# A change to a kernel

A Trainium2 kernel in Tile for eight cores. Each change is traced through the code before it is run; then its result is given, and at the end why.

## The inputs

From the reference program:

~~~python
D_MODEL = 1024
BATCH = 1
SEQ = 1024
DEPTH = 1
D_RNN = D_MODEL
RG_HEADS = 4
RG_BLOCK = D_RNN // RG_HEADS
RG_C = 8.0
CONV4_WIDTH = 4
D_CONV = D_MODEL
CONV3_WIDTH = 3
D_FF = ((8 * D_MODEL + 3 * 256 - 1) // (3 * 256)) * 256
PLE_DIM = 256
EPS = 1e-6
IN_SPLITS = (D_RNN, D_RNN, D_CONV, D_CONV, D_CONV, D_MODEL, D_MODEL)
W_IN = sum(IN_SPLITS)
IN_OFFSETS = tuple(int(v) for v in np.cumsum(IN_SPLITS)[:-1])
kernel_name = "hybrid_rglru_shortconv_block"
_drawn_inputs = setup_float32
def setup_float32(seed: int = 0) -> dict:
    key = jax.random.key(0)
    ks = jax.random.split(key, 20)
    def nrm(k, shape, fan_in):
        return jax.random.normal(k, shape, jnp.float32) * (fan_in ** -0.5)
    def gain(k, shape):
        return 1.0 + 0.05 * jax.random.normal(k, shape, jnp.float32)
    def bias(k, shape):
        return 0.02 * jax.random.normal(k, shape, jnp.float32)
    x = jax.random.normal(ks[0], (BATCH, SEQ, D_MODEL), jnp.float32)
    p = jax.random.normal(ks[1], (DEPTH, BATCH, SEQ, PLE_DIM), jnp.float32)
    g_mix = gain(ks[2], (DEPTH, D_MODEL))
    w_in = nrm(ks[3], (DEPTH, D_MODEL, W_IN), D_MODEL)
    conv4_w = nrm(ks[4], (DEPTH, CONV4_WIDTH, D_RNN), CONV4_WIDTH)
    conv4_b = bias(ks[5], (DEPTH, D_RNN))
    w_rg_r = nrm(ks[6], (DEPTH, RG_HEADS, RG_BLOCK, RG_BLOCK), RG_BLOCK)
    b_rg_r = bias(ks[7], (DEPTH, RG_HEADS, RG_BLOCK))
    w_rg_i = nrm(ks[8], (DEPTH, RG_HEADS, RG_BLOCK, RG_BLOCK), RG_BLOCK)
    b_rg_i = bias(ks[9], (DEPTH, RG_HEADS, RG_BLOCK))
    a_c = jax.random.uniform(ks[10], (DEPTH, D_RNN), jnp.float32, minval=0.9, maxval=0.999)
    a0 = a_c ** (1.0 / RG_C)
    lru_lambda = jnp.log(a0) - jnp.log1p(-a0)
    conv3_w = nrm(ks[11], (DEPTH, CONV3_WIDTH, D_CONV), CONV3_WIDTH)
    w_out = nrm(ks[12], (DEPTH, D_MODEL, D_MODEL), D_MODEL)
    g_ffn = gain(ks[13], (DEPTH, D_MODEL))
    w_gate_up = nrm(ks[14], (DEPTH, D_MODEL, 2 * D_FF), D_MODEL)
    w_down = nrm(ks[15], (DEPTH, D_FF, D_MODEL), D_FF)
    g_ple = gain(ks[16], (DEPTH, D_MODEL))
    w_ple_gate = nrm(ks[17], (DEPTH, D_MODEL, D_MODEL), D_MODEL)
    w_ple = nrm(ks[18], (DEPTH, PLE_DIM, D_MODEL), PLE_DIM)
    g_final = gain(ks[19], (D_MODEL,))
    return {"x": x, "p": p, "g_mix": g_mix, "w_in": w_in, "conv4_w": conv4_w,
            "conv4_b": conv4_b, "w_rg_r": w_rg_r, "b_rg_r": b_rg_r, "w_rg_i": w_rg_i,
            "b_rg_i": b_rg_i, "lru_lambda": lru_lambda, "conv3_w": conv3_w, "w_out": w_out,
            "g_ffn": g_ffn, "w_gate_up": w_gate_up, "w_down": w_down, "g_ple": g_ple,
            "w_ple_gate": w_ple_gate, "w_ple": w_ple, "g_final": g_final}
def setup_float32(seed=0):
    import zlib
    import numpy as np
    out = dict(_drawn_inputs(seed))
    spreads = {}
    factors = {'b_rg_r': 62.554, 'b_rg_i': 38.711, 'g_ple': 7.587}
    for name, (base, spread) in spreads.items():
        noise = np.random.default_rng([zlib.crc32(name.encode()), seed]).standard_normal(out[name].shape)
        drawn = base * np.exp(spread * noise) if base else spread * noise
        out[name] = __import__('jax').numpy.asarray(drawn.astype(out[name].dtype))
    for name, factor in factors.items():
        out[name] = (out[name] * factor).astype(out[name].dtype)
    return out
def setup_inputs():
    return {k: jnp.asarray(v).astype(jnp.bfloat16) for k, v in setup_float32(0).items()}
~~~

## The kernel

This version passes the check below.

~~~python
from contextlib import ExitStack
from concourse import mybir, bass
from concourse.masks import make_identity
from concourse.libnrt import PhysicalAddress, get_dma_mask_from_physical, logical_to_physical_core_id
from concourse.replica_groups import get_hbm_peer
BF = mybir.dt.bfloat16
F32 = mybir.dt.float32
ALU = mybir.AluOpType
ACT = mybir.ActivationFunctionType
ET = mybir.EngineType
EPS = 1e-6
GROUPS = [list(range(8))]
HALF = 512
TOK = 64
FFH = 1408
CHUNKS = ((0, 512), (512, 512), (1024, 384))
def input_shard_spec():
    own = ("core_a", "core_b", "hbm")
    return {
        "w_rg_r": (None, None, None, "hbm"),
        "w_rg_i": (None, None, None, "hbm"),
        "b_rg_r": (None, ("core_a", "core_b"), "hbm"),
        "b_rg_i": (None, ("core_a", "core_b"), "hbm"),
        "lru_lambda": (None, own),
        "w_down": (None, "hbm", None),
        "conv3_w": (None, None, own),
        "conv4_w": (None, None, own),
        "conv4_b": (None, own),
    }
def kernel(tc, ins, outs):
    nc = tc.nc
    pe, act, dve, pool, sp = nc.tensor, nc.scalar, nc.vector, nc.gpsimd, nc.sync
    pid = sp.partition_id()
    par = pid % 2
    oth = (pid // 2) * 2 + (pid + 1) % 2
    with ExitStack() as es:
        cpool = es.enter_context(tc.sbuf_pool(name="const", bufs=1))
        wpool = es.enter_context(tc.sbuf_pool(name="wts", bufs=1))
        spool = es.enter_context(tc.sbuf_pool(name="stream", bufs=2))
        psum = es.enter_context(tc.psum_pool(name="psum", bufs=1))
        es.enter_context(tc.manual_schedule(engines={ET.PE, ET.Activation, ET.SP, ET.DVE, ET.Pool}))
        def mm_tile(name):
            return psum.tile([128, 512], F32, name=name, tag="mm", bufs=4)
        def aux_tile(name):
            return psum.tile([128, 512], F32, name=name, tag="aux", bufs=2)
        def tp_f32(name):
            return psum.tile([128, 512], F32, name=name, tag="tp", bufs=2)
        def tp_tile(name, shape):
            return psum.tile(shape, BF, name=name, tag="tp", bufs=2)
        rowsA = cpool.tile([32, 128], BF, name="rowsA")
        dve.memset(rowsA[:], 0.0)
        rowsG = cpool.tile([8, 128], BF, name="rowsG")
        rowsC = cpool.tile([16, 128], BF, name="rowsC")
        dve.memset(rowsC[:], 0.0)
        expo = cpool.tile([128, 2], F32, name="expo")
        dve.memset(expo[:], -0.5)
        mone = cpool.tile([128, 1], F32, name="mone")
        dve.memset(mone[:], -1.0)
        ident = cpool.tile([128, 128], BF, name="ident")
        make_identity(nc, ident[:])
        pairs = {}
        for kf in (1, 4):
            pairs[kf] = cpool.tile([128, 128], F32, name=f"pair{kf}")
            dve.memset(pairs[kf][:], 0.0)
            for a in range(2):
                for b in range(2):
                    dve.tensor_scalar(pairs[kf][a * 64:(a + 1) * 64, b * 64:(b + 1) * 64],
                                      ident[a * 64:(a + 1) * 64, a * 64:(a + 1) * 64], kf / 1024, None, op0=ALU.mult)
        sel = []
        for a in range(2):
            sel.append(cpool.tile([128, 128], F32, name=f"sel{a}"))
            dve.memset(sel[a][:], 0.0)
            dve.tensor_copy(sel[a][:, a * 64:(a + 1) * 64], pairs[1][:, 0:64])
        wout = wpool.tile([128, 8, 1024], BF, name="wout")
        wgu = wpool.tile([128, 8, 2 * FFH], BF, name="wgu")
        wd = wpool.tile([128, 11, 1024], BF, name="wd")
        wpg = wpool.tile([128, 8, 1024], BF, name="wpg")
        wpl = wpool.tile([128, 2, 1024], BF, name="wpl")
        ppool = es.enter_context(ExitStack())
        p1 = ppool.enter_context(tc.sbuf_pool(name="p1", bufs=1))
        queue = []
        def ld(out, in_, limit=896 * 1024, after=None):
            q = sp.dma_start(out=out, in_=in_)
            ahead = 0
            for other, size in reversed(queue):
                if ahead + size > limit:
                    tc.add_manual_dep(
                        q.ins, other.ins.name,
                        mybir.DependencyInfo(mybir.DependencyClass.Sync, mybir.DependencyReason.DATA),
                        reason="bound the loads in flight")
                    break
                ahead += size
            if after is not None:
                tc.add_manual_dep(
                    q.ins, after.ins.name,
                    mybir.DependencyInfo(mybir.DependencyClass.Sync, mybir.DependencyReason.DATA),
                    reason="let a broadcast go first")
            size = 2
            for n in out.shape:
                size *= n
            queue.append((q, size))
        x_ap = ins["x"][0]
        xt = p1.tile([128, 1024], BF, name="xt")
        for s in range(2):
            ld(xt[s * TOK:(s + 1) * TOK, :], x_ap[bass.ds(pid * TOK + s * HALF, TOK), :])
        act.dma_start(out=rowsG[:], in_=ins["g_mix"][0].rearrange("(k p) -> k p", p=128))
        act.dma_start(out=rowsA[8:9, :], in_=ins["lru_lambda"][:, :])
        pool.dma_start(out=rowsA[9:13, :], in_=ins["conv4_w"][0])
        pool.dma_start(out=rowsA[13:14, :], in_=ins["conv4_b"][:, :])
        pool.dma_start(out=rowsA[14:17, :], in_=ins["conv3_w"][0])
        pool.dma_start(out=rowsA[17:18, :], in_=ins["b_rg_r"][0])
        pool.dma_start(out=rowsA[18:19, :], in_=ins["b_rg_i"][0])
        win = {}
        w_in = ins["w_in"][0].rearrange("(k p) c -> p k c", p=128)
        def load_win(name, blk, idx, after=None):
            win[name] = p1.tile([128, 8, 128], BF, name="win_" + name)
            ld(win[name][:], w_in[:, :, bass.ds(idx * 128 + blk * 1024, 128)], after=after)
        xs = []
        def load_xs(s):
            t = cpool.tile([128, 512], BF, name=f"xs{s}")
            for c in range(2):
                ld(t[c * 64:(c + 1) * 64, :],
                   x_ap[bass.ds(pid * TOK + s * HALF, TOK), c * 512:(c + 1) * 512])
            xs.append(t)
        load_win("Xw", 0, pid)
        load_win("C", 3, pid)
        xbuf = p1.tile([128, 3 + 1024], BF, name="xbuf")
        vbuf = p1.tile([128, 2 + 1024], BF, name="vbuf")
        for t, n in ((xbuf, 3), (vbuf, 2)):
            dve.memset(t[:, 0:n], 0.0)
        hzero = cpool.tile([128, 1], F32, name="hzero")
        dve.memset(hzero[:], 0.0)
        hprev = [hzero[:]]
        def ft(name):
            return p1.tile([128, 512], F32, name=name, tag="f", bufs=5)
        def bt(name):
            return p1.tile([128, 512], BF, name=name, tag="b", bufs=7)
        colsA = cpool.tile([128, 32], F32, name="colsA")
        colsC = cpool.tile([128, 16], F32, name="colsC")
        def columns(rows, cols, n):
            t = tp_tile("tpr", [128, n])
            pe.transpose(t[:], rows[:], ident[0:n, 0:n])
            dve.tensor_copy(cols[:], t[:])
        lam = colsA[:, 8:9]
        w4 = [colsA[:, 9 + i:10 + i] for i in range(4)]
        b4 = colsA[:, 13:14]
        w3 = [colsA[:, 14 + i:15 + i] for i in range(3)]
        hb = cpool.tile([128, 2], F32, name="hb")
        gcol = {"g_ffn": colsC[:, 0:8].rearrange("p (c j) -> p j c", c=2),
                "g_ple": colsC[:, 8:16].rearrange("p (c j) -> p j c", c=2)}
        lt = cpool.tile([128, 8], F32, name="lt")
        l2 = cpool.tile([128, 4], F32, name="l2")
        cc = cpool.tile([128, 2], F32, name="cc")
        def decay():
            act.activation(lt[:, 1:2], lam, ACT.Abs)
            act.activation(lt[:, 2:3], lt[:, 1:2], ACT.Exp, scale=-1.0)
            pool.tensor_scalar(lt[:, 3:4], lt[:, 2:3], 1.0, None, op0=ALU.add)
            act.activation(lt[:, 4:5], lt[:, 3:4], ACT.Ln)
            pool.tensor_scalar(lt[:, 5:6], lt[:, 3:4], -1.0, 1e-30, op0=ALU.add, op1=ALU.max)
            pool.tensor_tensor(lt[:, 6:7], lt[:, 5:6], mone[:], op=ALU.pow)
            pool.tensor_tensor(l2[:, 0:1], lt[:, 4:5], lt[:, 6:7], op=ALU.mult)
            pool.tensor_scalar(l2[:, 1:2], lt[:, 3:4], 1.0, None, op0=ALU.is_equal)
            pool.tensor_tensor(l2[:, 0:1], l2[:, 0:1], l2[:, 1:2], op=ALU.add)
            pool.tensor_tensor(l2[:, 2:3], l2[:, 0:1], lt[:, 2:3], op=ALU.mult)
            pool.tensor_scalar(l2[:, 3:4], lam, -1.0, 0.0, op0=ALU.mult, op1=ALU.max)
            pool.tensor_tensor(lt[:, 7:8], l2[:, 2:3], l2[:, 3:4], op=ALU.add)
            pool.tensor_scalar(cc[:, 0:1], lt[:, 7:8], -4.0, None, op0=ALU.mult)
            pool.tensor_scalar(cc[:, 1:2], lt[:, 7:8], 4.0, None, op0=ALU.mult)
        xT = [[p1.tile([128, 8, 4, TOK], BF, name=f"xT{h}{hf}") for hf in range(2)] for h in range(2)]
        xh = [[p1.tile([128, 4, TOK], BF, name=f"xh{h}{hf}") for hf in range(2)] for h in range(2)]
        def block(h, name, hfs=(0, 1), ps=None):
            ps = mm_tile("ps" + name) if ps is None else ps
            for hf in hfs:
                for k in range(4):
                    pe.matmul(ps[:], win[name][:, hf * 4 + k, :], xT[h][hf][:, :, k, :],
                              start=(hf == 0 and k == 0), stop=(hf == 1 and k == 3))
            return ps
        def conv4(h):
            lo = h * 512
            b = xbuf
            a0 = ft("cva")
            dve.tensor_scalar(a0[:], b[:, lo:lo + 512], w4[0], b4, op0=ALU.mult, op1=ALU.add)
            for j in range(1, 4):
                a1 = ft("cvb") if j < 3 else p1.tile([128, 512], BF, name="xc", tag="xc", bufs=2)
                dve.scalar_tensor_tensor(a1[:], b[:, lo + j:lo + j + 512], w4[j], a0[:], op0=ALU.mult, op1=ALU.add)
                a0 = a1
            return a0
        def entered(buffers, stream, sems=1):
            c = tc.collective(replica_groups=GROUPS, shared_outs=buffers, sems=sems, stream=stream)
            co = c.__enter__()
            return c, co, co.sems
        def pair_send(co, sem, *moves):
            for arm in tc.SwitchCoreId([ET.Pool], n=128):
                peer = get_hbm_peer(arm.pa)
                for out, in_ in moves:
                    co.remote_dma(out, in_, remote_sem=sem, pid=peer.peer_pid, routing_id=peer.peer_routing_id,
                                  dma_engine_mask=peer.peer_dma_mask)
            co.wait_inc(sem, 16 * len(moves), acquire=[out for out, _ in moves])
        hx = [cpool.tile([128, 2, 512], BF, name=f"hx{s}") for s in range(2)]
        sx = [cpool.tile([128, 2], F32, name=f"sx{s}") for s in range(2)]
        def hidden_moves(s):
            return [(t[s][:, 1, :] if t is hx else t[s][:, 1:2], t[s][:, 0, :] if t is hx else t[s][:, 0:1])
                    for t in (hx, sx)]
        mTs = {}
        scrap = cpool.tile([128, 1], F32, name="scrap")
        def preload(func):
            act.activation(scrap[:], hzero[:], func)
        def half(h, hook):
            lo = h * 512
            if h == 0:
                cx, co, rem, xco = first
            else:
                xco = p1.tile([128, 512], BF, name="xco", tag="xco", bufs=2)
                cx, co, (rem,) = entered([xco[:]], f"x{h}")
            if h == 0:
                ps, psC = block(h, "Xw", (0,)), block(h, "C", (0,))
                block(h, "Xw", (1,), ps)
            else:
                ps = block(h, "Xw")
            act.copy(xbuf[:, 3 + lo:3 + lo + 512], ps[:])
            xcw = conv4(h)
            hook("Xw0")
            pair_send(co, rem, (xco[:], xcw[:]))
            if h == 0:
                for hf in range(2):
                    co.wait_inc(sems0[3 + hf], share_n[1, hf], acquire=[xT[1][hf][:]])
            cx.__exit__(None, None, None)
            hook("Xw")
            psC = block(h, "C") if h else block(h, "C", (1,), psC)
            cC = bt("cC")
            act.copy(cC[:], psC[:])
            hook("C")
            psX = block(h, "X3")
            dve.tensor_tensor(vbuf[:, 2 + lo:2 + lo + 512], cC[:], psX[:], op=ALU.mult)
            s0 = p1.tile([128, 512], F32, name="s0", tag="s0", bufs=1)
            pool.tensor_scalar(s0[:], vbuf[:, lo:lo + 512], w3[0], None, op0=ALU.mult)
            s1 = p1.tile([128, 512], F32, name="s1", tag="s1", bufs=1)
            pool.tensor_scalar(s1[:], vbuf[:, lo + 1:lo + 513], w3[1], None, op0=ALU.mult)
            s2 = p1.tile([128, 512], F32, name="s2", tag="s2", bufs=1)
            pool.tensor_scalar(s2[:], vbuf[:, lo + 2:lo + 514], w3[2], None, op0=ALU.mult)
            pool.tensor_tensor(s2[:], s2[:], s1[:], op=ALU.add)
            pool.tensor_tensor(s2[:], s2[:], s0[:], op=ALU.add)
            hook("X3")
            mT = spool.tile([128, 8, TOK], BF, name="mT")
            cx, co, sems = entered([mT[:]] + [t for t, _ in hidden_moves(0)] * h, f"a{h}", sems=1 + h)
            rem = sems[0]
            psY = block(h, "Y")
            G = bt("G")
            act.activation(G[:], psY[:], ACT.Gelu_apprx_tanh)
            hook("Y")
            preload(ACT.Exp)
            if h == 0:
                psB = block(h, "B")
            pg = []
            for gi in range(2):
                pr_ = aux_tile("rg")
                pe.matmul(pr_[:], wrg[:, gi, 0, :], xcw[:], start=True, stop=False)
                pg.append(pr_)
            for gi in range(2):
                pe.matmul(pg[gi][:], wrg[:, gi, 1, :], xco[:], start=False, stop=True)
            if h == 1:
                psB = block(h, "B")
            tr = ft("tr")
            act.activation(tr[:], pg[0][:], ACT.Tanh, bias=hb[:, 0:1], scale=0.5)
            a = p1.tile([128, 512], F32, name="a", tag="a", bufs=1)
            act.activation(a[:], tr[:], ACT.Exp, bias=cc[:, 0:1], scale=cc[:, 0:1])
            th = ft("th")
            act.activation(th[:], tr[:], ACT.Tanh, bias=cc[:, 1:2], scale=cc[:, 1:2])
            ti = bt("ti")
            act.activation(ti[:], pg[1][:], ACT.Tanh, bias=hb[:, 1:2], scale=0.5)
            hook("rg", co, sems)
            a2 = ft("a2")
            dve.tensor_tensor(a2[:], a[:], a[:], op=ALU.mult)
            m2 = ft("m2")
            dve.scalar_tensor_tensor(m2[:], a2[:], 1.0, th[:], op0=ALU.add, op1=ALU.mult)
            mu = ft("mu")
            act.activation(mu[:], m2[:], ACT.Sqrt, scale=0.25)
            preload(ACT.Gelu_apprx_tanh)
            wi = ft("wi")
            dve.scalar_tensor_tensor(wi[:], ti[:], 1.0, xcw[:], op0=ALU.add, op1=ALU.mult)
            yc = bt("yc")
            dve.tensor_tensor(yc[:], s2[:], psB[:], op=ALU.mult)
            u = ft("u")
            dve.tensor_tensor(u[:], wi[:], mu[:], op=ALU.mult)
            hs = p1.tile([128, 512], F32, name="hs", tag="hs", bufs=1)
            dve.tensor_tensor_scan(hs[:], a[:], u[:], hprev[0], op0=ALU.mult, op1=ALU.add)
            if h == 0:
                hprev[0] = cpool.tile([128, 1], F32, name="hlast")[:]
                dve.tensor_copy(hprev[0], hs[:, 511:512])
            psR = block(h, "GR")
            tR = bt("tR")
            act.activation(tR[:], psR[:], ACT.Tanh, scale=0.5)
            hook("GR")
            psG = block(h, "GC")
            tG = bt("tG")
            act.activation(tG[:], psG[:], ACT.Tanh, scale=0.5)
            if h == 1:
                preload(ACT.Silu)
            hook("GC")
            gh = bt("gh")
            dve.tensor_tensor(gh[:], G[:], hs[:], op=ALU.mult)
            e1 = bt("e1")
            dve.scalar_tensor_tensor(e1[:], tR[:], 1.0, gh[:], op0=ALU.add, op1=ALU.mult)
            e2 = bt("e2")
            dve.scalar_tensor_tensor(e2[:], tG[:], 1.0, yc[:], op0=ALU.add, op1=ALU.mult)
            m = p1.tile([128, 512], BF, name="m", tag="m", bufs=2)
            dve.tensor_tensor(m[:], e1[:], e2[:], op=ALU.add)
            n = co.remote_dma_broadcast_einops(mT[:], m[:], remote_sem=rem,
                                               rearrange="R p (S t) -> S p R t", sizes=dict(S=8))
            co.wait_inc(rem, n, acquire=[mT[:]])
            cx.__exit__(None, None, None)
            mTs[h] = mT
        x1 = [spool.tile([128, 512], F32, name=f"x1_{s}", bufs=1) for s in range(2)]
        xb = [spool.tile([128, 512], BF, name=f"xb_{s}", bufs=1) for s in range(2)]
        r_ = {}
        hTs, aTs = {}, {}
        def stats_a(src, out):
            sq = spool.tile([128, 512], BF, name="sqs", tag="sqs", bufs=1)
            act.activation(sq[:], src[:], ACT.Square, accum_out=out)
        def stats_b(terms, k, name):
            me = cpool.tile([128, 1], F32, name=name + "m")
            r = cpool.tile([128, 1], F32, name=name)
            pm = tp_f32("pm")
            for j, (mat, t) in enumerate(terms):
                pe.matmul(pm[:, 0:1], mat[:], t, start=(j == 0), stop=(j == len(terms) - 1))
            dve.tensor_scalar(me[:], pm[:, 0:1], k * EPS, None, op0=ALU.add)
            pool.tensor_tensor(r[:], me[:], expo[:, 0:1], op=ALU.pow)
            return r[:]
        def rstd(terms, k, name):
            return stats_b([(pairs[k], t) for t in terms], k, name)
        def rstd_pair(s):
            return stats_b([(sel[a], sx[s][:, a:a + 1]) for a in range(2)], 1, f"rx{s}")
        def transposed(out, src, gains, js):
            n = len(js)
            tp = tp_tile("tph", [128, n, 2, TOK])
            for i, j in enumerate(js):
                pe.transpose(tp[:, i, :, :], src[:, j * 128:(j + 1) * 128], ident[:])
            sl = slice(js[0], js[0] + n)
            dve.tensor_tensor(out[:, sl, :, :], tp[:],
                              gains[:, sl, :].unsqueeze(3).to_broadcast([128, n, 2, TOK]), op=ALU.mult)
        def hidden_T(s):
            transposed(hx[s][:, 0, :].rearrange("p (j c t) -> p j c t", j=4, c=2), xb[s], gcol["g_ffn"],
                       (0, 1, 2, 3))
        def hidden_T2(s):
            hTs[s] = spool.tile([128, 4, 2, TOK], BF, name="hT", tag="hT", bufs=2)
            transposed(hTs[s][:], xb[s], gcol["g_ple"], (0, 1, 2, 3))
        def colmm(ps, k_pairs, ln=512):
            n = len(k_pairs)
            for i, (lhsT, ra, rb) in enumerate(k_pairs):
                pe.matmul(ps[0:64, :ln], lhsT, ra, start=(i == 0), stop=(i == n - 1))
                pe.matmul(ps[64:128, :ln], lhsT, rb, start=(i == 0), stop=(i == n - 1))
        sums = {}
        def w_out_stage(s):
            ps = mm_tile("pso")
            colmm(ps, [(mTs[s][:, k, :], wout[:, k, 0:512], wout[:, k, 512:1024]) for k in range(8)])
            dve.scalar_tensor_tensor(xb[s][:], ps[:], 0.5, xs[s][:], op0=ALU.mult, op1=ALU.add)
            dve.scalar_tensor_tensor(x1[s][:], ps[:], 0.5, xs[s][:], op0=ALU.mult, op1=ALU.add)
            stats_a(x1[s], sx[s][:, 0:1])
        pss = {}
        def gu_mm(s, ci, up, lo=0, hi=8):
            off, ln = CHUNKS[ci]
            base = FFH * up + off
            if lo == 0:
                pss[s, ci, up] = mm_tile("gu")
            for k in range(lo, hi):
                o = (k % 4 * 2 + k // 4) * TOK
                for a in range(2):
                    pe.matmul(pss[s, ci, up][a * 64:(a + 1) * 64, :ln], hx[s][:, a, o:o + TOK],
                              wgu[:, k, base:base + ln], start=(k == 0), stop=(k == 7))
        def gu_act(s, ci):
            ln = CHUNKS[ci][1]
            sl = late.tile([128, 512], BF, name="sl", tag="sl", bufs=2)
            act.activation(sl[:, :ln], pss[s, ci, 0][:, :ln], ACT.Silu, scale=r_[s])
            avs[s, ci] = late.tile([128, 512], BF, name="av", tag="av", bufs=3)
            dve.scalar_tensor_tensor(avs[s, ci][:, :ln], pss[s, ci, 1][:, :ln], r_[s], sl[:, :ln],
                                     op0=ALU.mult, op1=ALU.mult)
        def gu_chunk(s, ci):
            gu_mm(s, ci, 0)
            gu_mm(s, ci, 1)
            gu_act(s, ci)
        def act_T(s, ci):
            off, ln = CHUNKS[ci]
            nb = ln // 128
            tp = tp_tile("tpa", [128, 4, 128])
            for j in range(nb):
                pe.transpose(tp[:, j, :], avs[s, ci][:, j * 128:(j + 1) * 128], ident[:])
            j0 = off // 128
            dve.tensor_copy(aTs[s][:, j0:j0 + nb, :], tp[:, 0:nb, :])
        psd = {}
        def down(s, slot, lo=0, hi=11):
            if lo == 0:
                psd[s, slot] = aux_tile("psd")
            ps = psd[s, slot]
            for j in range(lo, hi):
                for c in range(2):
                    pe.matmul(ps[c * 64:(c + 1) * 64, :], aTs[s][:, j, slot * TOK:(slot + 1) * TOK],
                              wd[:, j, c * 512:(c + 1) * 512], start=(j == 0), stop=(j == 10 and slot == 1))
        def down_send(s):
            act.copy(ys[s][:], psd[s, 1][:])
            pair_send(co, sems[5 + s], (yr[s][:], ys[s][:]))
        def down_add(s):
            for c in range(2):
                pe.matmul(psd[s, 0][c * 64:(c + 1) * 64, :], ident[:, c * 64:(c + 1) * 64], yr[s][:],
                          start=False, stop=True)
            dve.tensor_tensor(xb[s][:], psd[s, 0][:], x1[s][:], op=ALU.add)
            dve.tensor_tensor(x1[s][:], psd[s, 0][:], x1[s][:], op=ALU.add)
            sums[s] = late.tile([128, 1], F32, name=f"sd{s}")
            stats_a(x1[s], sums[s][:])
        def ple_p(s):
            ps = mm_tile("psp")
            colmm(ps, [(pT[:, k, s, :], wpl[:, k, 0:512], wpl[:, k, 512:1024]) for k in range(2)])
            act.activation(pps[s][:], ps[:], ACT.Copy, scale=0.5)
        def ple_q(s, sl):
            pool.tensor_tensor(x1[s][:, sl], x1[s][:, sl], pps[s][:, sl], op=ALU.add)
        psz = {}
        PIECES = (slice(0, 320), slice(320, 512))
        def ple_mm(s, f):
            psz[s, f] = mm_tile("psz")
            sl = PIECES[f]
            for k in range(8):
                for c in range(2):
                    pe.matmul(psz[s, f][c * 64:(c + 1) * 64, 0:sl.stop - sl.start], hTs[s][:, k % 4, k // 4, :],
                              wpg[:, k, c * 512 + sl.start:c * 512 + sl.stop], start=(k == 0), stop=(k == 7))
        fin = {0: [], 1: []}
        def ple_act(s, f):
            sl = PIECES[f]
            act.activation(tgs[s][:, sl], psz[s, f][:, 0:sl.stop - sl.start], ACT.Tanh, scale=r_[s])
        def ple_dve(s, f):
            sl = PIECES[f]
            tg = tgs[s][:, sl]
            dve.tensor_tensor(tg, tg, pps[s][:, sl], op=ALU.mult)
            dve.tensor_tensor(x1[s][:, sl], tg, x1[s][:, sl], op=ALU.add)
            sq = spool.tile([128, 512], BF, name="sqs", tag="sqs", bufs=1)
            st = late.tile([128, 1], F32, name=f"st{s}{f}")
            act.activation(sq[:, sl], x1[s][:, sl], ACT.Square, accum_out=st[:])
            fin[s].append(st[:])
        def out_send(s, co, sems):
            ev = every[:, :, s * 512:(s + 1) * 512]
            for arm in tc.SwitchCoreId([ET.Pool], n=512):
                node, rank = arm.node_id_4, arm.logical % 8
                root = PhysicalAddress.from_phys(
                    logical_to_physical_core_id(arm.logical - rank, node), node_id=node)
                co.remote_dma(ev[:, rank, :], obs[s][:], remote_sem=sems[rank // 4], pid=root.pnc,
                              routing_id=root.rid,
                              dma_engine_mask=get_dma_mask_from_physical(arm.pa.phys, root.phys))
                if rank:
                    for sem, n in ((sems[0], 4), (sems[1], 2)):
                        for i in range(n):
                            co.remote_sem_update(sem, pid=arm.pa.pnc, routing_id=arm.pa.rid, dma_engine_mask=0xFFFF)
            for g, n in ((0, 64), (1, 32)):
                co.wait_inc(sems[g], n, acquire=[ev[:, g * 4:(g + 1) * 4, :]])
        def out_store(s):
            ev = every[:, :, s * 512:(s + 1) * 512]
            o_v = outs[0][0].rearrange("(s r t) (c f) -> s c t r f", s=2, r=8, c=2)
            for arm in tc.SwitchCoreId([ET.SP], n=512):
                if arm.logical % 8 == 0:
                    for g in range(2):
                        for c in range(2):
                            sp.dma_start(out=o_v[s, c][:, g * 4:(g + 1) * 4, :],
                                         in_=ev[c * 64:(c + 1) * 64, g * 4:(g + 1) * 4, :])
        warm = tp_tile("warm", [128, 128])
        preload(ACT.Exp)
        for i in range(52):
            pe.transpose(warm[:], ident[:], ident[:])
        xco0 = p1.tile([128, 512], BF, name="xco", tag="xco", bufs=2)
        cx0, co0, sems0 = entered([xco0[:]] + [xT[h][hf][:] for h in range(2) for hf in range(2)], "x0", sems=5)
        ms = p1.tile([128, 2], F32, name="ms")
        me = p1.tile([128, 1], F32, name="me0")
        rs = p1.tile([128, 1], F32, name="rs0")
        xn = p1.tile([128, 1024], BF, name="xn")
        act.activation(xn[:, 0:512], xt[:, 0:512], ACT.Square, scale=1.0 / 32, accum_out=ms[:, 0:1])
        dve.scalar_tensor_tensor(xn[:, 512:1024], xt[:, 512:1024], 1.0 / 1024, xt[:, 512:1024],
                                 op0=ALU.mult, op1=ALU.mult, accum_out=ms[:, 1:2])
        dve.scalar_tensor_tensor(me[:], ms[:, 0:1], EPS, ms[:, 1:2], op0=ALU.add, op1=ALU.add)
        pool.tensor_tensor(rs[:], me[:], expo[:, 0:1], op=ALU.pow)
        colsG = cpool.tile([128, 8], F32, name="colsG")
        colt = aux_tile("colt")[:].bitcast(BF)[:, 0:8]
        pe.transpose(colt, rowsG[:], ident[0:8, 0:8])
        dve.tensor_copy(colsG[:], colt)
        for i in range(6):
            pe.transpose(warm[:], ident[:], ident[:])
        tps = []
        for hf in range(2):
            cs = slice(hf * 512, (hf + 1) * 512)
            dve.tensor_scalar(xn[:, cs], xt[:, cs], rs[:], None, op0=ALU.mult)
            tps.append(psum.tile([128, 4, 2, TOK], BF, name="tpx", tag="mm", bufs=4))
            for kk in range(4):
                pe.transpose(tps[hf][:, kk, :, :], xn[:, cs.start + kk * 128:cs.start + (kk + 1) * 128], ident[:])
        share_n = {}
        def share_ev(h, hf):
            return dve.tensor_tensor(xh[h][hf][:], tps[hf][:, :, h, :],
                                     colsG[:, hf * 4:hf * 4 + 4].unsqueeze(2).to_broadcast([128, 4, TOK]), op=ALU.mult)
        def share_send(h, hf):
            share_n[h, hf] = co0.remote_dma_broadcast_einops(
                xT[h][hf][:].rearrange("p r k t -> p r (k t)"), xh[h][hf][:].rearrange("p k t -> p (k t)"),
                remote_sem=sems0[1 + h * 2 + hf], repeat="R p f -> S p R f")
        gate = share_ev(0, 0)
        share_send(0, 0)
        share_ev(0, 1)
        share_send(0, 1)
        columns(rowsA, colsA, 32)
        dve.tensor_scalar(hb[:], colsA[:, 17:19], 0.5, None, op0=ALU.mult)
        for i in range(48):
            pe.transpose(warm[:], ident[:], ident[:])
        load_win("X3", 4, pid, after=gate)
        load_win("Y", 1, pid)
        load_win("B", 2, pid)
        wrg = p1.tile([128, 2, 2, 128], BF, name="wrg")
        for gi, nm in enumerate(("w_rg_r", "w_rg_i")):
            flat = ins[nm][0].rearrange("h i j -> (h i) j")
            ld(wrg[:, gi, 0, :], flat[bass.ds(pid * 128, 128), :])
            ld(wrg[:, gi, 1, :], flat[bass.ds(oth * 128, 128), :])
        load_win("GR", 5, pid)
        load_win("GC", 6, pid)
        load_xs(0)
        load_xs(1)
        w_out_v = ins["w_out"][0].rearrange("(k p) c -> p k c", p=128)
        for q in range(8):
            ld(wout[:, q, :], w_out_v[:, q, :])
        pr = cpool.tile([128, 256], BF, name="pr")
        for s in range(2):
            ld(pr[s * 64:(s + 1) * 64, :], ins["p"][0, 0][bass.ds(pid * TOK + s * HALF, TOK), :])
        wgu_v = ins["w_gate_up"][0].rearrange("(k p) c -> p k c", p=128)
        for off, ln in CHUNKS:
            for up in range(2):
                for kh in range(4):
                    sl = slice(kh * 2, kh * 2 + 2)
                    ld(wgu[:, sl, up * FFH + off:up * FFH + off + ln],
                       wgu_v[:, sl, bass.ds(par * FFH + (up * 2 * FFH + off), ln)])
        wd_v = ins["w_down"][0].rearrange("(k p) c -> p k c", p=128)
        for q in range(11):
            ld(wd[:, q, :], wd_v[:, q, :])
        ld(wpl[:], ins["w_ple"][0].rearrange("(k p) c -> p k c", p=128))
        wpg_v = ins["w_ple_gate"][0].rearrange("(k p) c -> p k c", p=128)
        for q in range(8):
            ld(wpg[:, q, :], wpg_v[:, q, :])
        gfin = cpool.tile([128, 512], BF, name="gfin")
        for c in range(2):
            ld(gfin[c * 64:(c + 1) * 64, :], ins["g_final"][c * 512:(c + 1) * 512].partition_broadcast(64))
        for hf in range(2):
            share_ev(1, hf)
            co0.wait_inc(sems0[1 + hf], share_n[0, hf], acquire=[xT[0][hf][:]])
        for hf in range(2):
            share_send(1, hf)
        decay()
        pool.dma_start(out=rowsC[0:8, :], in_=ins["g_ffn"][0].rearrange("(k p) -> k p", p=128))
        pool.dma_start(out=rowsC[8:16, :], in_=ins["g_ple"][0].rearrange("(k p) -> k p", p=128))
        first = (cx0, co0, sems0[0], xco0)
        def hook0(at, *_):
            pass
        def hook1(at, co=None, sems=None):
            if at == "C":
                columns(rowsC, colsC, 16)
            elif at == "Y":
                w_out_stage(0)
            elif at == "rg":
                hidden_T(0)
                pair_send(co, sems[1], *hidden_moves(0))
            elif at == "GC":
                r_[0] = rstd_pair(0)
        half(0, hook0)
        half(1, hook1)
        ppool.close()
        late = es.enter_context(tc.sbuf_pool(name="late", bufs=1, reuse_waits="tile"))
        avs = {}
        aTs = [late.tile([128, 11, 128], BF, name=f"aT{s}") for s in range(2)]
        ys = [late.tile([128, 512], BF, name=f"ys{s}") for s in range(2)]
        yr = [late.tile([128, 512], BF, name=f"yr{s}") for s in range(2)]
        every = late.tile([128, 8, 1024], BF, name="every")
        pT = late.tile([128, 2, 2, TOK], BF, name="pT")
        tgs = [late.tile([128, 512], F32, name="tg")] * 2
        pps = [late.tile([128, 512], F32, name=f"pp{s}") for s in range(2)]
        obs = [late.tile([128, 512], BF, name=f"ob{s}") for s in range(2)]
        cx, co, sems = entered([every[:], hx[1][:, 1, :], sx[1][:, 1:2], yr[0][:], yr[1][:]], "o", sems=7)
        gu_chunk(0, 0)
        gu_chunk(0, 1)
        w_out_stage(1)
        act_T(0, 0)
        gu_mm(0, 2, 0)
        gu_mm(0, 2, 1, 0, 4)
        hidden_T(1)
        pair_send(co, sems[4], *hidden_moves(1))
        gu_mm(0, 2, 1, 4, 8)
        gu_act(0, 2)
        act_T(0, 1)
        tpp = tp_tile("tpp", [128, 2, 2, TOK])
        for k in range(2):
            pe.transpose(tpp[:, k, :, :], pr[:, k * 128:(k + 1) * 128], ident[:])
        dve.tensor_copy(pT[:], tpp[:])
        ALL = slice(0, 512)
        down(0, 1, 0, 8)
        act_T(0, 2)
        down(0, 1, 8, 11)
        down_send(0)
        down(0, 0)
        r_[1] = rstd_pair(1)
        gu_chunk(1, 0)
        down_add(0)
        gu_chunk(1, 1)
        act_T(1, 0)
        hidden_T2(0)
        ple_p(0)
        ple_q(0, ALL)
        gu_chunk(1, 2)
        act_T(1, 1)
        ple_p(1)
        down(1, 1, 0, 8)
        act_T(1, 2)
        down(1, 1, 8, 11)
        down_send(1)
        r_[0] = rstd([sums[0][:]], 4, "h0")
        down(1, 0)
        down_add(1)
        ple_mm(0, 0)
        ple_act(0, 0)
        hidden_T2(1)
        ple_q(1, ALL)
        ple_dve(0, 0)
        ple_mm(0, 1)
        ple_act(0, 1)
        r_[1] = rstd([sums[1][:]], 4, "h1")
        ple_dve(0, 1)
        ple_mm(1, 0)
        ple_act(1, 0)
        rf0 = rstd(fin[0], 1, "rf0")
        dve.scalar_tensor_tensor(obs[0][:], x1[0][:], rf0, gfin[:], op0=ALU.mult, op1=ALU.mult)
        out_send(0, co, sems[0:2])
        ple_dve(1, 0)
        sl = PIECES[0]
        pool.tensor_tensor(x1[1][:, sl], x1[1][:, sl], gfin[:, sl], op=ALU.mult)
        ple_mm(1, 1)
        ple_act(1, 1)
        ple_dve(1, 1)
        sl = PIECES[1]
        pool.tensor_tensor(x1[1][:, sl], x1[1][:, sl], gfin[:, sl], op=ALU.mult)
        rf1 = rstd(fin[1], 1, "rf1")
        dve.tensor_scalar(obs[1][:], x1[1][:], rf1, None, op0=ALU.mult)
        out_send(1, co, sems[2:4])
        cx.__exit__(None, None, None)
        out_store(0)
        out_store(1)
~~~

## The check

Each version is built for the chip and then run in the instruction-level simulator with its race detector on. The run must end, and the outputs must be finite and agree with the reference within bounds. A version can fail by a data race, a semaphore race, a deadlock, NaN or inf, wrong values, a read of memory that it has not written, or a refusal by the build. The simulator fills memory that was never written with NaN and refuses most reads of bytes that still belong to an earlier tile. Tile gives a tile its slot at its first write; tiles of one tag take their slots in the order in which the code first writes them, while other ready work may be reordered; a deadlock over slots is found when the kernel is built.

## Change 1, to the kernel above

~~~diff
--- before.py
+++ after.py
@@ -249,8 +249,14 @@
             act.activation(G[:], psY[:], ACT.Gelu_apprx_tanh)
             hook("Y")
             preload(ACT.Exp)
+            def gate_R():
+                psR = block(h, "GR")
+                tR = bt("tR")
+                act.activation(tR[:], psR[:], ACT.Tanh, scale=0.5)
+                return tR
             if h == 0:
                 psB = block(h, "B")
+                tR = gate_R()
             pg = []
             for gi in range(2):
                 pr_ = aux_tile("rg")
@@ -287,10 +293,8 @@
             if h == 0:
                 hprev[0] = cpool.tile([128, 1], F32, name="hlast")[:]
                 dve.tensor_copy(hprev[0], hs[:, 511:512])
-            psR = block(h, "GR")
-            tR = bt("tR")
-            act.activation(tR[:], psR[:], ACT.Tanh, scale=0.5)
-            hook("GR")
+            if h == 1:
+                tR = gate_R()
             psG = block(h, "GC")
             tG = bt("tG")
             act.activation(tG[:], psG[:], ACT.Tanh, scale=0.5)
@@ -413,27 +417,30 @@
         def ple_q(s, sl):
             pool.tensor_tensor(x1[s][:, sl], x1[s][:, sl], pps[s][:, sl], op=ALU.add)
         psz = {}
-        PIECES = (slice(0, 320), slice(320, 512))
+        PIECES = ((slice(0, 256), slice(256, 512)), (slice(0, 320), slice(320, 512)))
         def ple_mm(s, f):
             psz[s, f] = mm_tile("psz")
-            sl = PIECES[f]
+            sl = PIECES[s][f]
             for k in range(8):
                 for c in range(2):
                     pe.matmul(psz[s, f][c * 64:(c + 1) * 64, 0:sl.stop - sl.start], hTs[s][:, k % 4, k // 4, :],
                               wpg[:, k, c * 512 + sl.start:c * 512 + sl.stop], start=(k == 0), stop=(k == 7))
         fin = {0: [], 1: []}
         def ple_act(s, f):
-            sl = PIECES[f]
+            sl = PIECES[s][f]
             act.activation(tgs[s][:, sl], psz[s, f][:, 0:sl.stop - sl.start], ACT.Tanh, scale=r_[s])
         def ple_dve(s, f):
-            sl = PIECES[f]
+            sl = PIECES[s][f]
             tg = tgs[s][:, sl]
             dve.tensor_tensor(tg, tg, pps[s][:, sl], op=ALU.mult)
             dve.tensor_tensor(x1[s][:, sl], tg, x1[s][:, sl], op=ALU.add)
+        def ple_sq(s, f):
+            sl = PIECES[s][f]
             sq = spool.tile([128, 512], BF, name="sqs", tag="sqs", bufs=1)
             st = late.tile([128, 1], F32, name=f"st{s}{f}")
             act.activation(sq[:, sl], x1[s][:, sl], ACT.Square, accum_out=st[:])
             fin[s].append(st[:])
+            pool.tensor_tensor(x1[s][:, sl], x1[s][:, sl], gfin[:, sl], op=ALU.mult)
         def out_send(s, co, sems):
             ev = every[:, :, s * 512:(s + 1) * 512]
             for arm in tc.SwitchCoreId([ET.Pool], n=512):
@@ -568,7 +575,7 @@
         yr = [late.tile([128, 512], BF, name=f"yr{s}") for s in range(2)]
         every = late.tile([128, 8, 1024], BF, name="every")
         pT = late.tile([128, 2, 2, TOK], BF, name="pT")
-        tgs = [late.tile([128, 512], F32, name="tg")] * 2
+        tgs = [late.tile([128, 512], F32, name=f"tg{s}") for s in range(2)]
         pps = [late.tile([128, 512], F32, name=f"pp{s}") for s in range(2)]
         obs = [late.tile([128, 512], BF, name=f"ob{s}") for s in range(2)]
         cx, co, sems = entered([every[:], hx[1][:, 1, :], sx[1][:, 1:2], yr[0][:], yr[1][:]], "o", sems=7)
@@ -588,9 +595,9 @@
             pe.transpose(tpp[:, k, :, :], pr[:, k * 128:(k + 1) * 128], ident[:])
         dve.tensor_copy(pT[:], tpp[:])
         ALL = slice(0, 512)
-        down(0, 1, 0, 8)
+        down(0, 1, 0, 4)
         act_T(0, 2)
-        down(0, 1, 8, 11)
+        down(0, 1, 4, 11)
         down_send(0)
         down(0, 0)
         r_[1] = rstd_pair(1)
@@ -603,36 +610,36 @@
         ple_q(0, ALL)
         gu_chunk(1, 2)
         act_T(1, 1)
-        ple_p(1)
-        down(1, 1, 0, 8)
+        r_[0] = rstd([sums[0][:]], 4, "h0")
+        ple_mm(0, 0)
+        ple_act(0, 0)
+        down(1, 1, 0, 4)
         act_T(1, 2)
-        down(1, 1, 8, 11)
+        down(1, 1, 4, 11)
         down_send(1)
-        r_[0] = rstd([sums[0][:]], 4, "h0")
+        ple_dve(0, 0)
+        ple_sq(0, 0)
         down(1, 0)
         down_add(1)
-        ple_mm(0, 0)
-        ple_act(0, 0)
-        hidden_T2(1)
-        ple_q(1, ALL)
-        ple_dve(0, 0)
         ple_mm(0, 1)
         ple_act(0, 1)
+        hidden_T2(1)
+        ple_p(1)
+        ple_q(1, ALL)
+        ple_dve(0, 1)
         r_[1] = rstd([sums[1][:]], 4, "h1")
-        ple_dve(0, 1)
+        ple_sq(0, 1)
         ple_mm(1, 0)
         ple_act(1, 0)
         rf0 = rstd(fin[0], 1, "rf0")
-        dve.scalar_tensor_tensor(obs[0][:], x1[0][:], rf0, gfin[:], op0=ALU.mult, op1=ALU.mult)
+        dve.tensor_scalar(obs[0][:], x1[0][:], rf0, None, op0=ALU.mult)
         out_send(0, co, sems[0:2])
         ple_dve(1, 0)
-        sl = PIECES[0]
-        pool.tensor_tensor(x1[1][:, sl], x1[1][:, sl], gfin[:, sl], op=ALU.mult)
         ple_mm(1, 1)
         ple_act(1, 1)
+        ple_sq(1, 0)
         ple_dve(1, 1)
-        sl = PIECES[1]
-        pool.tensor_tensor(x1[1][:, sl], x1[1][:, sl], gfin[:, sl], op=ALU.mult)
+        ple_sq(1, 1)
         rf1 = rstd(fin[1], 1, "rf1")
         dve.tensor_scalar(obs[1][:], x1[1][:], rf1, None, op0=ALU.mult)
         out_send(1, co, sems[2:4])
~~~

### Trace

1. The hunks, in the diff's order.
 - `gate_R()` wraps the GR block. Half 0 calls it after `block(h, "B")`, half 1 at the old place. Touches tags "mm" and "b". `hook("GR")` goes.
 - `PIECES` becomes per share: s=0 is 0:256 and 256:512, s=1 is 0:320 and 320:512. `ple_mm`, `ple_act` and `ple_dve` index `PIECES[s][f]`.
 - `ple_sq` takes the Square out of `ple_dve` and adds a Pool multiply of `x1[s][:, sl]` by `gfin`.
 - `tgs` becomes two tiles.
 - Both `down(s, 1, ...)` calls split at 4 instead of 8.
 - The tail is reordered: `r_[0]`, `ple_mm(0, 0)` and `ple_act(0, 0)` move before `down(1, 1)`, and `ple_p(1)` moves later. `obs[0]` loses its `gfin` factor.

2. GR in half 0, operands. `win["GR"]` is loaded after `wrg` on SP, in `load_win("GR", 5, pid)`. Does that load need something issued later than the new matmul? Its manual dependencies name only earlier entries of `queue`, and the `after=gate` of X3 names an early DVE write. It writes a p1 tile of its own. `xT[0]` is complete, since B reads it just before. The matmul can wait for the load, but not in a cycle.

3. GR, PSUM. The "mm" order in half 0 is tpx, tpx, Xw, C, X3, Y, B, GR, GC. With 4 slots, X3 and Y take the tpx slots, B takes Xw's, GR takes C's and GC takes X3's. The tpx tiles are last read by `share_ev(1, hf)`, earlier in the code. C is freed by `act.copy(cC[:], psC[:])` and X3 by the `vbuf` product. B lives until `yc`; the fourth allocation after it is C of half 1, and `yc` precedes that. The rg tiles are on tag "aux". Every release is earlier in the code than the write that needs it.

4. GR, tag "b" with 7 slots. Half 0 now writes cC, G, tR, ti, yc, tG, gh, e1, e2.
 - The eighth, e1, needs cC, read by the `vbuf` product. The ninth, e2, takes the slot of ti, read by `wi`.
 - Half 1 writes cC, G, ti, yc, tR, tG, gh, e1, e2. Its cC can take the slot of half 0's G, freed by `gh`; its G and ti can take those of tR and gh, freed by `e1`.
 - Its yc and tR can take those of yc and tG, freed by `e2`; tG and gh need e1 and e2, freed by `m`.
 All of those readers come earlier in the code, so no slot wait points forward.

5. Does `tR` exist on both paths? `tR = gate_R()` runs under `h == 0` or `h == 1`, before `e1` reads it. Inside `gate_R`, `h` is the enclosing parameter. Neither hook function tests "GR", so the removed hook carried no instruction or wait. The Tanh lies between other Exp and Tanh calls; the Trainium skill's page on activation LUTs puts exp and tanh in one set, so only cost could be at stake there.

6. Do the down splits read blocks not yet written? `act_T(s, 0)` writes `aTs[s]` blocks 0..3, `act_T(s, 1)` 4..7 and `act_T(s, 2)` 8..10. `down(s, 1, 0, 4)` reads 0..3, then j=4..10 runs after `act_T(s, 2)`. `start` is at j=0 and `stop` at j=10, once each. The interposed transposes write a "tp" bank while the sum sits in an "aux" bank, so no has_written bit of the sum is cleared between the calls.

7. Does moving `r_[0]` damage an earlier user? `gu_act(0, 2)` is the last share-0 user of the first `r_[0]`, long before. `r_[1]` from `rstd_pair(1)` serves `gu_act(1, 0..2)`; it is replaced only after all three. `sums[0]` is written by `stats_a` in `down_add(0)`, before the new rstd. `hTs[0]` is written by `hidden_T2(0)`, before `ple_mm(0, 0)`, and `pps[0]` before `ple_dve(0, 0)`.

8. The "mm" slots in the tail run gu(1,0)×2, gu(1,1)×2, psp0, gu(1,2)×2, psz00, psz01, psp1, psz10, psz11. psz00 needs gu(1,1,1), read by `gu_act(1, 1)`. psz01 needs psp0, read by `ple_p(0)`. psp1 and psz10 need the two gu(1,2) tiles. psz11 needs psz00, read by `ple_act(0, 0)`. On "aux", psd(1,1) follows the `ys[0]` copy and psd(1,0) follows `down_add(0)`. No circle.

9. Could the engine orders form a cycle around `down_send(1)`? Pool runs `ple_q(0)`, the h0 pow, the pair send and its wait, the `gfin` multiply of piece (0,0), `ple_q(1)`, the h1 pow, the multiply of (0,1), the rf0 pow, then `out_send(0)`. ACT reaches `ys[1]` after `ple_act(0, 0)`, which needs only the h0 pow, before the send on Pool. Each core sends before it waits, and its send needs nothing from the peer's later work. `down_add(1)` comes after on PE. The chain advances.

10. Does `ple_sq` spoil the statistic? `act.activation(sq[:, sl], x1[s][:, sl], ACT.Square, accum_out=st[:])` is traced before the Pool write to the same bytes, so Tile records a write-after-read and orders the two. The statistic therefore uses x1 without `gfin`. The later `ple_dve(0, 1)` touches 256:512 only, disjoint from the 0:256 already scaled. `sqs` has one slot, and its only writer is ACT, without a reader elsewhere.

11. Is `gfin` applied exactly once? Share 0: two multiplies over 0:256 and 256:512, then `dve.tensor_scalar(obs[0][:], x1[0][:], rf0, ...)` without `gfin`. Share 1: 0:320 and 320:512, with both old explicit multiplies removed. All 512 columns are covered once. Pool reads only SBUF operands here, fp32 and bf16, and `gfin` was loaded by two `ld` calls over all 128 partitions.

12. Does late `ple_p(1)` leave an early read of `pps[1]`? `ple_q(1, ALL)` directly follows it and `ple_dve(1, 0)` is later. `ple_q(1)` adds into `x1[1]` after `stats_a` of `down_add(1)` has read it, an order Tile tracks, so `sums[1]` keeps the value before PLE. `ple_dve(1, ·)` then adds the product, as intended.

13. `tgs`: each share's two pieces cover 0:512, and each is written by `ple_act` before `ple_dve` reads it. The growth is 2 KiB per partition in `late`. That pool opens after p1 closes; its large tiles (`every` 16384 bytes, `aTs` 5632, `ys` and `yr` 4096, `tgs` and `pps` 8192, others under 8 KiB) come to about 42 KiB against about 74 KiB for p1, so the peak does not rise.

14. The `rstd` inputs: `fin[0]` holds two terms before `rf0`, since `ple_sq(0, 0)` and `ple_sq(0, 1)` both precede it; `fin[1]` likewise before `rf1`. The "tp" tiles pm and tpa alternate in PE order, each read by a DVE op before the second next one. Semaphores of `out_send` and their counts are untouched.

15. Weighing. Nothing found reads early, double-scales or closes a wait cycle. The riskiest new access is the in-place Pool multiply by `gfin` while ACT squares the same slice; the tracked write-after-read on `x1[s][:, sl]` closes it, and the dropped `gfin` in `obs[0]` matches it. The forecast is that the version passes.

Verdict before the run: it passes the check (chance of passing: 92 in 100).

### Result

The version passed the check.

## Why change 1 passed

A near version read memory that it had not written, or went out of bounds:

~~~text
concourse.bass_interp.WorkerFailure: Worker process crashed during simulation: 1 (exit code 1), 2 (exit code 1)
Worker 1 raised RuntimeError: Attempt to read data for sbuf tensor pp1_1283 (id: 136) accessed memory that's potentially conflicting with
- xn_254 (line 477, id: 54)
- win_X3_337 (line 116, id: 56)
(The other workers' errors are in this exception's `raised`, and on stderr.)
~~~

From that version to this one:

~~~diff
--- before.py
+++ after.py
@@ -624,7 +624,7 @@
         ple_mm(0, 1)
         ple_act(0, 1)
-        ple_q(1, ALL)
         hidden_T2(1)
         ple_p(1)
+        ple_q(1, ALL)
         ple_dve(0, 1)
         r_[1] = rstd([sums[1][:]], 4, "h1")
~~~

The easiest place to break is the move of `ple_p(1)`. It was traced ahead of `down(1, 1, 0, 8)`; now it follows `hidden_T2(1)`. `ple_p(1)` is the only writer of `pps[1]`, through `act.activation(pps[s][:], ps[:], ACT.Copy, scale=0.5)`. `ple_q(1, ALL)` reads that tile into `x1[1]`. The order `ple_p(1)`, `ple_q(1, ALL)` makes the ACT write come first in the code, so the Pool read depends on it; `ple_dve(1, 0)` and `ple_dve(1, 1)` read later.

The near version has `ple_q(1, ALL)` after `ple_act(0, 1)`, with `ple_p(1)` two calls below. No write of `pps[1]` precedes that read, so the read has no producer to depend on. The message names `pp1_1283` and reports its bytes as potentially conflicting with `xn_254` and `win_X3_337`. Both are tiles of pool `p1`, closed before `late` was opened. The deciding rule comes from the check's text and the message: a tile gets its slot at its first write, and the simulator refuses most reads of bytes that still belong to an earlier tile, this Pool read among them. In the kernel before the change, the early `ple_p(1)` protected the same read.

The other new in-place writes hold too: `ple_sq` squares `x1[s][:, sl]` before Pool multiplies that slice by `gfin`, and `obs[0]` drops its own `gfin` factor.

On a chip. No chip run of this version is shown, and a pass in the simulator leaves that open.

The trace in hindsight. The forecast was right. Step 12 decided it by placing `ple_p(1)` before `ple_q(1, ALL)`, although step 15 ranked the `gfin` multiply as the riskiest access.

Step 9 is false in "the pair send and its wait": by default `co.wait_inc` executes nothing on Pool, and later accesses to the `acquire=` buffers wait, here `yr[s]`.

Step 14 is false in "pm and tpa alternate in PE order": `tph` shares the tag, and the pm tiles of `h1`, `rf0` and `rf1` are consecutive.

The pass settles the doubts on slots, `gfin` and space for the simulator.

To carry over. When a producer call such as `ple_p(1)` moves later in the code, find every read of its tile and check that each still comes after the write. In a pool that reuses closed space, such a read meets an earlier tile's bytes.
